# A change to a kernel

A Trainium2 kernel in raw Bass. Each change is traced through the code before it is run; then its result is given, and at the end why.

## The inputs

From the reference program:

~~~python
D_MODEL = 1024
BATCH = 1
SEQ = 1024
DEPTH = 1
ATT_HEADS = 8
HEAD_DIM = 64
D_ATT = ATT_HEADS * HEAD_DIM
Q_BLOCK = 128
ATT_SCALE = HEAD_DIM ** -0.5
FORGET_BIAS_MEAN = 2.0
D_CONV = 256
CONV_WIDTH = 31
POOL_WINDOWS = (2, 4, 8, 16)
N_POOL = len(POOL_WINDOWS)
POOL_GROUP = 64
D_POOL = N_POOL * POOL_GROUP
D_MIX = D_ATT + D_CONV + D_POOL
D_IN = 3 * D_ATT + ATT_HEADS + 2 * D_CONV + D_POOL
D_FF = 2816
FFN_CONV_WIDTH = 3
EPS = 1e-6
NEG = -1e30
DEPTH_2 = 2
CHUNK = 64
N_A_LAYERS = DEPTH_2 // 2
N_B_LAYERS = DEPTH_2 - N_A_LAYERS
RET_HEADS = 8
RET_QK_DIM = D_MODEL // RET_HEADS
RET_V_DIM = 2 * RET_QK_DIM
RET_QK_WIDTH = RET_HEADS * RET_QK_DIM
RET_WIDTH = RET_HEADS * RET_V_DIM
RET_IN_WIDTH = 2 * RET_QK_WIDTH + 2 * RET_WIDTH
DIFF_HEADS = 8
DIFF_HEAD_DIM = D_MODEL // (2 * DIFF_HEADS)
DIFF_V_DIM = 2 * DIFF_HEAD_DIM
DIFF_QK_WIDTH = DIFF_HEADS * 2 * DIFF_HEAD_DIM
DIFF_WIDTH = DIFF_HEADS * DIFF_V_DIM
DIFF_IN_WIDTH = DIFF_QK_WIDTH + DIFF_WIDTH
def setup_inputs(seed=0):
    out = dict(first_inputs(seed))
    for name, value in second_inputs(seed + 1).items():
        if name != "x":
            out[name + "_2"] = value
    return out
def setup_inputs(seed=0):
    import zlib
    import numpy as np
    out = dict(_drawn_inputs(seed))
    spreads = {}
    factors = {'q_norm_g': 7.245,
     'k_norm_g': 6.254,
     'conv_ln_g': 4.063,
     'conv_ln_b': 3.712,
     'post_norm_2': 2.973,
     'kv_norm_2': 3.611,
     'lam_q2_2': 24.224,
     'lam_k2_2': 200.0,
     'sub_norm_b_2': 105.061,
     'lam_k1_2': 3.436}
    for name, (base, spread) in spreads.items():
        noise = np.random.default_rng([zlib.crc32(name.encode()), seed]).standard_normal(out[name].shape)
        drawn = base * np.exp(spread * noise) if base else spread * noise
        out[name] = __import__('jax').numpy.asarray(drawn.astype(out[name].dtype))
    for name, factor in factors.items():
        out[name] = (out[name] * factor).astype(out[name].dtype)
    return out
~~~

## The kernel

This version passes the check below. Parts that the changes do not touch are left out, as marked.

~~~python
from contextlib import ExitStack
import math
import numpy as np
import concourse.bass as bass
from concourse import mybir
from concourse.alu_op_type import AluOpType as ALU
F32 = mybir.dt.float32
F32R = mybir.dt.float32r
BF16 = mybir.dt.bfloat16
ACT = mybir.ActivationFunctionType
AX = mybir.AxisListType.X
P = 128
S = 1024
D = 1024
KT = D // P
# ... lines 16 to 22 left out
FF_TILES = 22
RET_HEADS = 8
DIFF_HEADS = 8
LAMBDA_INIT = 0.8 - 0.6 * math.exp(-0.3 * 1)
UNIT = 2048
# ... lines 28 to 44 left out
U_MIX = 0
# ... lines 46 to 48 left out
UP_FIRST = 4
# ... lines 50 to 54 left out
U_RET = U_DOWN + DOWN_UNITS
U_DIFF = U_RET + 4 * RET_HEADS
U_WOB = U_DIFF + 2 * DIFF_HEADS
U_WOA = U_RET + 4 * (RET_HEADS - 1)
NU = U_WOB + 8
def build(nc, io, counts, stop=None):
    made = {"pe": {}, "act": {}, "dve": {}}
    with ExitStack() as ctx:
# ... lines 63 to 70 left out
        K = 1024
        A = at("A", [P, KT, S], F32, 0)
        HH = at("HH", [P, KT, S], F32R, 32 * K)
        HL = at("HL", [P, KT, S], F32R, 64 * K)
        XR = at("XR", [P, KT, S], F32, 32 * K)
        RAW = at("RAW", [P, UNIT], F32, 96 * K)
        rbx = at("rbx", [P, S], F32, 104 * K)
        WH = [at(f"WH{n}", [P, UNIT], F32R, (112 + 8 * n) * K) for n in range(2)]
        WL = [at(f"WL{n}", [P, UNIT], F32R, (128 + 8 * n) * K) for n in range(2)]
# ... lines 80 to 99 left out
        def work(name, shape, dt, off):
            return at(name, shape, dt, W0 + off)
        def ps(name, cols):
            return ctx.enter_context(nc.psum_tensor(name, [P, cols], F32))
        PB = [ps("PB0", 1024), ps("PB1", 1024)]
# ... lines 105 to 107 left out
        def sem(name):
            return ctx.enter_context(nc.semaphore(name))
# ... lines 110 to 117 stand in the diff
        x_in = [sem(f"x_in{n}") for n in range(KT)]
        con_in = sem("con_in")
        tabs = sem("tabs")
        spilled = sem("spilled")
        reloaded = sem("reloaded")
        w_in = [sem(f"w_in{n}") for n in range(KT // 2)]
        x_again = [sem(f"x_again{n}") for n in range(4)]
        stored = sem("stored")
        conv_taps = sem("conv_taps")
        pooled = sem("pooled")
        swapped = sem("swapped")
# ... lines 129 to 132 left out
        summed = sem("summed")
        x_out = [sem(f"x_out{n}") for n in range(4)]
        x_back = sem("x_back")
        u_out = [sem("u_out0"), sem("u_out1")]
# ... lines 137 to 141 left out
        def p_(name, n=0, m=None):
            a, k = PAR[name]
            return par[:, a + n:a + n + (k - n if m is None else m)]
# ... lines 145 to 168 left out
            def mark(self, name):
                assert name not in self.names, name
                self.names[name] = len(self.names) + 1
                return 1
        def at_mark(x, other, name, i=None):
            got = counts.get(other, {}).get(x.phase)
            if got is None:
                return 1
            base, per, names = got
            return base + names[name] if i is None else i * per + (base + names[name])
        def done_in(other, phase, name):
            got = counts.get(other, {}).get(phase)
            return got[0] + got[2][name] if got else 1
# ... lines 182 to 191 left out
        def mm3(pe, out, wh, wl, xh, xl, start, stop):
            first = pe.e.matmul(out, wh, xh, start=start, stop=False)
# ... lines 194 to 206 left out
        def dense(pe, out, slot, tile, xh, xl, name, nk=KT, koff=0, kstride=P, toff=1024,
                  woff=0, start=True, stop=True):
            last = None
            for h in range(2):
                for k in range(nk):
# ... lines 212 to 214 left out
                    last, first = mm3(pe, out[:, h * HALF:(h + 1) * HALF],
# ... lines 216 to 225 left out
        def dense_unit(pe, outs, slot, xh, xl, names, order=range(KT), each=None, begun=False, step=None):
            order = list(order)
            for k in order:
                if pe.tiles_of:
                    pe.e.wait_ge(dve_done, tile_ready(pe, k))
                for tile in range(2):
                    for h in range(2):
                        c = tile * 1024 + k * P
                        last, first = mm3(pe, outs[tile][:, h * HALF:(h + 1) * HALF],
# ... lines 235 to 248 left out
        def warm(pe, bank, n, cols=HALF):
# ... lines 250 to 265 left out
        def norm1_pe(pe, ph):
# ... lines 267 to 282 left out
            for k in first_tiles():
                for tile in range(2):
                    for h in range(2):
                        c = tile * 1024 + k * P
                        last, first = mm3(pe, PB[tile][:, h * HALF:(h + 1) * HALF],
# ... lines 288 to 296 left out
        def norm1_act(act, ph):
# ... lines 298 to 300 left out
            for c in range(KT // 2):
                e.wait_ge(w_in[c], 16)
                ins = e.activation(first_chunk(WH[0], c), first_chunk(RAW, c), ACT.Copy)
# ... lines 304 to 318 left out
        def norm1_dve(dve, ph):
# ... lines 320 to 348 left out
            def low(k):
                e.wait_ge(act_done, at_mark(dve, "act", f"hi{k}"))
                e.tensor_tensor(HL[:, k, :], A[:, k, :], HH[:, k, :].bitcast(F32), ALU.subtract).then_inc(
                    dve_done, dve.mark(f"lo{k}"))
# ... lines 353 to 398 left out
        FIRST_BANKS = [PB[m // 2][:, half_of(m % 2)] for m in range(4)] + [TB[0], TB[1], OB[0], OB[1]]
        TOKEN_BANKS = [tuple(PB[0][:, half_of(b)] for b in range(2)), tuple(PB[1][:, half_of(b)] for b in range(2)),
# ... lines 401 to 456 left out
            def store(a, b):
                e.wait_ge(dve_done, at_mark(act, "dve", f"add{b - 1}_0"))
                e.dma_start(io["out"].rearrange("(k p) s -> p k s", p=P)[:, a:b, :],
                            A[:, a:b, half_of(0)]).then_inc(stored, 16)
# ... lines 461 to 569 left out
        OUT_BANKS = [PB[0], PB[1], TBB, OBB] * 2
# ... lines 571 to 605 left out
        def out_dve(dve, ph, u0, add, nth=0):
# ... lines 607 to 784 left out
        DB, AO = OB[1], OB[0]
# ... lines 786 to 825 left out
        def project(pe, part, i, u0, ahead, freed, bank=DB, begun=False):
# ... lines 827 to 993 left out
        def norm_half_act(act, x, h, i, bank=DB):
# ... lines 995 to 1015 left out
        def rope_half_act(act, x, h, i, bank=DB, first=False):
            act.e.wait_ge(pe_done, at_mark(act, "pe", f"D{x}{h}", i))
            act.e.activation(rope_buffers(x, h, i, first)[0], bank[:, :], ACT.Copy).then_inc(act_done, act.mark(f"raw{x}{h}"))
        def rope_half_dve(dve, x, h, i, first=False):
# ... lines 1020 to 1031 left out
        def value_half_act(act, h, i, bank=DB):
# ... lines 1033 to 1379 left out
        def first_norms_act(act):
            e = act.e
            def half(n):
                x, h = FIRST[n]
                e.wait_ge(pe_done, at_mark(act, "pe", f"D{x}{h}"))
                bank = PB["qk".index(x)][:, h * HALF:(h + 1) * HALF]
# ... lines 1386 to 1445 left out
        def taps(dve, js):
            for d in js:
                wd = p_("dw", CONV_W - 1 - d, 1)
                if d == 0:
                    ins = dve.e.tensor_scalar(cacc[:, 0, :], hc[:, 0, :], wd, p_("dwb", 0, 1), ALU.mult, ALU.add)
                else:
                    dve.e.wait_ge(dve_done, done_in("dve", *tap_before[0]))
                    ins = dve.e.scalar_tensor_tensor(cacc[:, 0, d:], hc[:, 0, 0:S - d], wd, cacc[:, 0, d:],
# ... lines 1454 to 1573 left out
        def att_dve(dve, ph):
# ... lines 1575 to 1594 left out
            for g in range(2):
                cols = slice(g * HALF, (g + 1) * HALF)
                dve.e.wait_ge(act_done, at_mark(dve, "act", f"hi{k}_{g}"))
                dve.e.tensor_tensor(HL[:, k, cols], oT[:, cols], HH[:, k, cols].bitcast(F32),
                                    ALU.subtract).then_inc(dve_done, dve.mark(f"lo{k}_0" if g == 0 else f"lo{k}"))
            conv_out_dve(dve)
# ... lines 1601 to 1606 stand in the diff
        XH += [at(f"XH{p}", [P, 4, HALF], F32R, (32 + 8 * (p - 3)) * K) for p in range(3, 7)]
        XL += [at(f"XL{p}", [P, 4, HALF], F32R, (64 + 8 * (p - 3)) * K) for p in range(3, 7)]
        XF += [at(f"XF{p}", [P, 4, HALF], F32, (64 + 8 * (p - 3)) * K) for p in range(3, 7)]
        G0 = work("G0", [P, S], F32, 0)
        V0 = work("V0", [P, S], F32, 4 * K)
        G = at("G", [P, 2, S], F32, 0)
        V = at("V", [P, 2, S], F32, 8 * K)
        m2 = at("m2", [P, 2, HALF], F32, 16 * K)
        qb = at("qb", [P, 2, HALF], F32, 20 * K)
        rb = at("rb", [P, 2, HALF], F32, 24 * K)
        UP_PHASES = ("ffn_up0", "ffn_up", "ffn_up_last")
        UP_LOOPS = (FF_TILES - UP_FIRST) // 2 - 2
        GATE, VAL = (PB[0], TBB), (PB[1], OBB)
        QUARTERS = {"11": (0, 0), "12": (0, 1), "21": (1, 0), "22": (1, 1)}
        PIECES = [("21", ALU.add, "22"), ("11", ALU.add, "12"), ("11", ALU.add, "22"), ("21", ALU.subtract, "11"),
                  ("22",), ("11",), ("12", ALU.subtract, "22")]
# ... lines 1623 to 1629 stand in the diff
        def x_quarter(name):
            k, h = QUARTERS[name]
            return A[:, 4 * k:4 * k + 4, h * HALF:(h + 1) * HALF]
        def piece(part, p):
            return part[p // 4][:, p % 4 * HALF:(p % 4 + 1) * HALF]
        def bank(j, n):
            return ((VAL, 0), (GATE, 1), (GATE, 0), (VAL, 1))[n][0][j][:, half_of(((0, 1, 0, 1))[n])]
        def up_at(other, t, name):
            it = (t - UP_FIRST) // 2
            ph, i = (UP_PHASES[0], 0) if it == 0 else (UP_PHASES[1], it - 1) if it <= UP_LOOPS else (UP_PHASES[2], 0)
            got = counts.get(other, {}).get(ph)
            return got[0] + i * got[1] + got[2][name] if got else 1
# ... lines 1642 to 1647 left out
        def counted(x, i, each, n):
            it = {UP_PHASES[0]: 0, UP_PHASES[1]: 1, UP_PHASES[2]: UP_LOOPS + 1}[x.phase]
            return it * each + n if i is None else i * each + (it * each + n)
# ... lines 1651 to 1666 left out
        def tag(j):
            return f"{j - UP_FIRST + 2}" if j >= UP_FIRST - 2 else f"first{j}"
# ... lines 1669 to 1680 left out
        def up_pe(pe, ph):
            def product(p, j, n, i):
                if j:
                    pe.e.wait_ge(dve_done, at_mark(pe, "dve", f"w{p}_0", i))
                else:
                    pe.e.wait_ge(dve_done, at_prev(pe, "dve", f"w{p}_1", i))
                    if ph == UP_PHASES[0]:
                        pe.e.wait_ge(dve_done, done_in("dve", "ffn_first", f"x{p}"))
                for k in range(4):
                    c = slice(p % 4 * HALF + k * P, p % 4 * HALF + (k + 1) * P)
                    wh, wl = WH[p // 4][:, c], WL[p // 4][:, c]
                    pe.e.matmul(bank(j, n), wh, XH[p][:, k, :], start=p < 4 and k == 0, stop=False, skip_group_check=True)
                    pe.e.matmul(bank(j, n), wh, XL[p][:, k, :], start=False, stop=False, skip_group_check=True)
                    mm = pe.e.matmul(bank(j, n), wl, XH[p][:, k, :], start=False, stop=k == 3, skip_group_check=True)
                mm.then_inc(pe_done, pe.mark(f"M{p}_{j}"))
            def body(i):
                for j in range(2):
                    pe.e.wait_ge(dve_done, at_prev(pe, "dve", f"cv_{j}", i))
                    pe.e.wait_ge(dve_done, at_prev(pe, "dve", f"cg_{j}", i))
                    product(0, j, 0, i)
# ... lines 1701 to 1711 stand in the diff
            if p == 0:
# ... lines 1713 to 1722 stand in the diff
                                XH[p][:, :, :].bitcast(F32), ALU.subtract).then_inc(dve_done, dve.mark(f"x{p}"))
        def piece_high(act, p, j, t):
            source = piece(WLF, p) if len(PIECES[p]) == 3 else raw_quarter(t % 2, PIECES[p][0])
            act.e.activation(piece(WH, p), source, ACT.Copy).then_inc(act_done, act.mark(f"wh{p}_{j}"))
        def piece_low(dve, p, j, t, i):
            dve.e.wait_ge(act_done, at_mark(dve, "act", f"wh{p}_{j}", i))
            source = piece(WLF, p) if len(PIECES[p]) == 3 else raw_quarter(t % 2, PIECES[p][0])
            dve.e.tensor_tensor(piece(WL, p), source, piece(WH, p).bitcast(F32), ALU.subtract).then_inc(
                dve_done, dve.mark(f"w{p}_{j}"))
# ... lines 1732 to 1740 left out
        def up_first_act(act):
# ... lines 1742 to 1746 left out
            def gate_value(j):
# ... lines 1748 to 1752 left out
                e.activation(V0[:, :], VAL[j % 2][:, :], ACT.Copy, scale=tap(act, j, 1, 2, None)).then_inc(
                    act_done, act.mark(f"av_{tag(j)}"))
            def silu(j):
                e.wait_ge(dve_done, at_mark(act, "dve", f"cg_{tag(j)}"))
                e.activation(G0[:, :], G0[:, :], ACT.Silu).then_inc(act_done, act.mark(f"si_{tag(j)}"))
            for p in range(3):
                mix_high(act, p)
            for j in range(3):
                gate_value(j)
                silu(j)
# ... lines 1763 to 1778 stand in the diff
            low_part(dve, U_FFN + 1)
            e.wait_ge(act_done, at_mark(dve, "act", "root"))
            for k in range(KT):
                if k % 2 == 0:
                    e.wait_ge(x_out[k // 2], 16)
                e.scalar_tensor_tensor(A[:, k, :], A[:, k, :], p_("norm2", k, 1), rbx[:, :],
                                       ALU.mult, ALU.mult).then_inc(dve_done, dve.mark(f"t{k}"))
            def scaled(j):
                for x, part in (("g", GATE), ("v", VAL)):
                    e.wait_ge(pe_done, at_mark(dve, "pe", f"{x}{j}"))
                    e.tensor_tensor(part[j % 2][:, :], part[j % 2][:, :], rbx[:, :], ALU.mult).then_inc(
                        dve_done, dve.mark(f"s{x}{j}"))
# ... lines 1791 to 1793 left out
            def product(j):
                e.wait_ge(act_done, at_mark(dve, "act", f"si_{tag(j)}"))
                e.wait_ge(dve_done, at_mark(dve, "dve", f"cv_{tag(j)}"))
                e.tensor_tensor(V0[:, :], G0[:, :], V0[:, :], ALU.mult).then_inc(dve_done, dve.mark(f"mu_{tag(j)}"))
# ... lines 1798 to 1801 left out
            product(0)
            mix_low(dve, 2)
            low_part(dve, U_FFN + 2)
            scaled(1)
            taps_of(1)
            product(1)
            low_part(dve, U_FFN + 3)
# ... lines 1809 to 1826 stand in the diff
        def up_pool(pool, high):
            def mixed(p):
                a, op, b = MIXES[p]
                for k in range(4):
                    ins = pool.tensor_tensor(XF[p][:, k, :], x_quarter(a)[:, k, :], x_quarter(b)[:, k, :], op)
                ins.then_inc(summed, 1)
            pool.wait_ge(dve_done, done_in("dve", "ffn_first", "t7"))
            mixed(2)
            for n in (U_FFN + 2, U_FFN + 3):
                high(n, 0, io["units"][n:n + 1])
            pool.wait_ge(raw_up[0], 16)
# ... lines 1838 to 1844 stand in the diff
            for t in range(UP_FIRST + 1, FF_TILES):
                pool.wait_ge(raw_up[t % 2], 16 * ((t - UP_FIRST) // 2 + 1))
                for p in (0, 1, 2, 3, 6):
                    pool.wait_ge(pe_done, up_at("pe", t - 1, f"M{p}_{(t - 1) % 2}"))
# ... lines 1849 to 1870 stand in the diff
                            tile_high(act, 0, k)
                        down_high(act, 0)
                    e.wait_ge(dve_done, at_mark(act, "dve", f"b4_{j}", i))
                    e.wait_ge(u_out[j], counted(act, i, 16, 8 * UP_FIRST))
                    e.activation(carry[:, 2 * j:2 * j + 1], epsc[:, 0:1], ACT.Copy)
                    e.activation(V[:, j, :], VAL[j][:, :], ACT.Copy, scale=tap(act, j, 1, 2, i)).then_inc(
# ... lines 1877 to 1879 left out
                    e.activation(G[:, j, :], GATE[j][:, :], ACT.Copy, scale=tap(act, j, 0, 2, i)).then_inc(
                        act_done, act.mark(f"ag_{j}"))
                    if build:
                        high(6)
                    e.wait_ge(dve_done, at_mark(act, "dve", f"cg_{j}", i))
                    e.activation(G[:, j, :], G[:, j, :], ACT.Silu).then_inc(act_done, act.mark(f"si_{j}"))
            in_phase(act, ph, body)
        def up_dve(dve, ph):
            e = dve.e
# ... lines 1889 to 1894 stand in the diff
                            piece_low(dve, p, j, j + 1, i)
                        elif p < 4:
# ... lines 1897 to 1918 stand in the diff
                        low(3)
                    combined("b4", 5, "ra", bank(j, 3), bank(j, 1), r, ALU.add)
                    if build:
                        low(5)
                    else:
                        down_low(dve, 0)
                    combined("c11", 6, "u", bank(j, 2), bank(j, 2), q, ALU.add)
# ... lines 1926 to 1932 left out
                    e.wait_ge(dve_done, at_mark(dve, "dve", f"cv_{j}", i))
                    e.tensor_tensor(V[:, j, :], G[:, j, :], V[:, j, :], ALU.mult).then_inc(
                        dve_done, dve.mark(f"mu_{j}"))
            in_phase(dve, ph, body)
        def down_at(part, k):
            off = W0 + (16 + 4 * k) * K if k < 6 else (32 + 4 * (k - 6)) * K
            return at(f"U{part}{k}", [P, HALF], F32R, off + (0 if part == "H" else 2 * K))
# ... lines 1940 to 1946 stand in the diff
        def tile_mark(other, name, h, k):
            if h == 0 and k < 4:
                return done_in(other, UP_PHASES[2], f"{name}{h}_{k}")
            return done_in(other, "ffn_last", f"{name}{h}_{k}")
        def tile_high(act, h, k):
# ... lines 1952 to 1955 left out
            else:
                act.e.wait_ge(pe_done, up_at("pe", FF_TILES - 1, "M2_1" if k < 6 else "M6_1"))
# ... lines 1958 to 1973 left out
        def down_pe(pe):
# ... lines 1975 to 1977 left out
            for n, (h, m, k) in enumerate(DOWN_SEQ):
# ... lines 1979 to 1992 left out
                mm, first = mm3(pe, DOWN_BANKS[m], WH[slot][:, c:c + P], WL[slot][:, c:c + P],
# ... lines 1994 to 2003 left out
        def down_act(act):
            e = act.e
            act.start("ffn_last", "ffn_up_last")
            for u in range(DOWN_UNITS):
# ... lines 2008 to 2011 left out
                if u == 1:
                    e.wait_ge(dve_done, up_at("dve", FF_TILES - 1, "mu_1"))
                    for n in range(2):
                        e.wait_ge(u_out[n], 16 * (FF_TILES // 2))
                    e.dma_start(A[:, :, :], io["xf"].rearrange("(k p) s -> p k s", p=P)).then_inc(x_back, 16)
                if 6 <= u < 12:
# ... lines 2018 to 2025 stand in the diff
                    square(act, 4 + (u - 18) // 2)
            square(act, 6)
            for k in range(KT):
                e.wait_ge(dve_done, at_mark(act, "dve", f"y1_{k}"))
                e.wait_ge(pe_done, at_mark(act, "pe", f"e{k}"))
                e.activation(HH[:, k, :], A[:, k, :], ACT.Copy, scale=p_("pre_a", k, 1)).then_inc(
# ... lines 2032 to 2039 left out
        def down_dve(dve):
# ... lines 2041 to 2048 left out
            for u in range(DOWN_UNITS):
# ... lines 2050 to 2055 left out
                        tile_low(dve, 1, k)
                if u in (5, 11, 16):
                    for m in range(4, 8) if u == 11 else range(4):
# ... lines 2059 to 2066 stand in the diff
            for k in range(3, KT - 1):
                gained_low(dve, k, "pre_a")
            output(1, 7)
            gained_low(dve, KT - 1, "pre_a")
        def ffn_sp(sp):
            def up(t):
                source = io["ups"][t - UP_FIRST] if t < FF_TILES else io["units"][U_DOWN + t - FF_TILES]
                sp.dma_start(RAWS[t % 2][:, :], source).then_inc(raw_up[t % 2], 16)
            def store(t, source, mark):
                sp.wait_ge(dve_done, mark)
                sp.dma_start(io["ub"][t], source).then_inc(u_out[t % 2], 16)
            def tile(n):
# ... lines 2079 to 2083 left out
                if n in (0, FF_TILES - 2):
                    for j in range(2):
                        sp.wait_ge(u_out[j], 16 * (FF_TILES // 2 - (n == 0)))
                sp.dma_start(us_in[n % 8][:, :], io["ub"][k][:, half_of(h)]).then_inc(u_in[n % 8], 16)
            for j in range(UP_FIRST - 1):
                if j == 2:
                    sp.wait_ge(unit_split, U_DOWN)
                    up(UP_FIRST)
                store(j, V0[:, :], done_in("dve", "ffn_first", f"mu_{tag(j)}"))
            sp.wait_ge(dve_done, done_in("dve", "ffn_first", "sv3"))
            up(UP_FIRST + 1)
# ... lines 2095 to 2107 stand in the diff
                        tile(n)
            for u in range(DOWN_UNITS):
                if u + 2 < DOWN_UNITS:
                    sp.wait_ge(unit_split, U_DOWN + u + 1)
# ... lines 2112 to 2122 left out
                    for k in range(8 + 4 * (u - 6), min(12 + 4 * (u - 6), FF_TILES)):
                        tile(FF_TILES + k)
        def gained_low(dve, k, gain):
# ... lines 2126 to 2149 stand in the diff
        kt = work("kt", [P, NB, P], F32, 12 * K)
        tmpr = work("tmpr", [P, S], F32, 12 * K)
# ... lines 2152 to 2159 left out
        BLOCK_BANKS = [OB[0], OB[1], TB[0], TB[1]]
# ... lines 2161 to 2177 left out
        def ret_pe(pe, ph):
# ... lines 2179 to 2194 left out
            def block(b, slot, part):
                tokens = slice(b * P, (b + 1) * P)
                for n in range(4):
                    k, w = 4 * part + n, slice(n * HALF, (n + 1) * HALF)
                    mm, first = mm3(pe, BLOCK_BANKS[b % 4][:, :], HH[:, k, tokens], HL[:, k, tokens],
# ... lines 2200 to 2205 left out
            def out_tile(m, h, slot, i):
                who, name = out_before(m, h, i is None)
                pe.e.wait_ge(act_done if who == "act" else dve_done, at_mark(pe, who, name, i))
                for f in range(2):
                    c = f * 1024 + m * P
                    mm, first = mm3(pe, out_bank(m, h, i is None), WH[slot][:, c:c + P], WL[slot][:, c:c + P],
# ... lines 2212 to 2358 left out
        def ret_end_dve(dve, u0, output):
# ... lines 2360 to 2366 left out
            def low(k, h):
                e.wait_ge(act_done, done_in("act", tiles_in(k, h), f"nh{k}_{h}"))
                e.tensor_tensor(HL[:, k, cols_of(h)], A[:, k, cols_of(h)], HH[:, k, cols_of(h)].bitcast(F32),
                                ALU.subtract).then_inc(dve_done, dve.mark(f"nl{k}_{h}"))
# ... lines 2371 to 2414 left out
            def high(h, i):
                for f in range(2):
                    act.e.wait_ge(pe_done, at_mark(act, "pe", f"ot{f}_{h}", i))
                    e.activation(yH[h][:, f, :], PB[0][:, cols_of(f)], ACT.Copy).then_inc(
                        act_done, act.mark(f"yh{f}_{h}"))
# ... lines 2420 to 2469 left out
        def ret_dve(dve, ph):
# ... lines 2471 to 2473 left out
            def variances(h, i):
                bank, blocks = PB[h], slice(4 * h, 4 * h + 4)
# ... lines 2476 to 2486 left out
            def normed(h, i):
                bank, blocks = PB[h], slice(4 * h, 4 * h + 4)
# ... lines 2489 to 2502 left out
            def low(h, i):
                for f in range(2):
                    dve.e.wait_ge(act_done, at_mark(dve, "act", f"yh{f}_{h}", i))
                    e.tensor_tensor(yL[h][:, f, :], PB[0][:, cols_of(f)], yH[h][:, f, :].bitcast(F32),
                                    ALU.subtract).then_inc(dve_done, dve.mark(f"yl{f}_{h}"))
            def states(first, after, i):
                dve.e.wait_ge(pe_done, at_mark(dve, "pe", f"U{first // 4}", i))
                for c in range(first, after):
                    u = PB[c // 4][:, (c % 4) * 256:(c % 4 + 1) * 256]
                    if c == 0:
                        ins = e.tensor_copy(st[:, 0, :], u)
                    else:
                        dve.e.wait_ge(dve_done, at_mark(dve, "dve", f"st{c}", i))
                        ins = e.scalar_tensor_tensor(st[:, c, :], st[:, c - 1, :], ret(4, i), u, ALU.mult, ALU.add)
# ... lines 2517 to 2654 left out
        def _(sp):
# ... lines 2656 to 2662 left out
            def load(n, m, source):
                sp.wait_ge(unit_split, m * 2 + n)
                sp.dma_start(RAW[:, :], source.rearrange("u p n -> p (u n)")).then_inc(raw_full[n % 2], 16)
# ... lines 2666 to 2671 left out
            def swaps(i, parts):
                for x, h in parts:
                    sp.wait_ge(act_done, at_mark(steps, "act", f"raw{x}{h}", i))
                    raw, turned = rope_buffers(x, h, i, i is None)
                    for a in range(4):
                        b = a ^ 1
                        sp.dma_start(turned[32 * a:32 * a + 32, :], raw[32 * b:32 * b + 32, :]).then_inc(
                            swapped if i is not None else swapped_first[2 * "qk".index(x) + h], 16)
            plain(1, 0)
            with sp.Fori(0, (U_DOWN - 2) // 2) as m:
                plain(2, m)
                plain(3, m)
            ffn_sp(sp)
# ... lines 2685 to 2692 stand in the diff
            swaps(None, (("q", 0), ("k", 0)))
            gained(U_DIFF + 2, 0)
            swaps(None, (("q", 1), ("k", 1)))
            steps.phase = "diff"
            with sp.Fori(0, DIFF_HEADS - 2) as i:
                gained(U_DIFF + 3, i)
                swaps(i, FIRST)
                gained(U_DIFF + 4, i)
# ... lines 2701 to 2705 left out
        def _(pool):
            def high(n, m, source):
                if n >= 2:
                    pool.wait_ge(unit_begun, m * 2 + n)
                pool.dma_start(WH[n % 2][:, :], source.rearrange("u p n -> p (u n)")).then_inc(hi_full[n % 2], 16)
# ... lines 2711 to 2717 left out
            def product(n):
                d, c, a, b = CONV_PIECES[n]
                weight = p_("dw", CONV_W * c + CONV_W - 1 - d, 1)
                if d == 0:
                    pool.wait_ge(dve_done, done_in("dve", "mix", f"hc{c}"))
                    ins = pool.tensor_scalar(cacc[:, c, a:b], hc[:, c, a:b], weight, p_("dwb", c, 1), ALU.mult, ALU.add)
                else:
                    if n >= 4:
                        pool.wait_ge(conv_taps, ended["sum", n - 2])
                    ins = pool.tensor_tensor(prod[:, n % 2, 0:b - a], hc[:, c, a - d:b - d],
                                             weight.to_broadcast([P, b - a]), ALU.mult)
                ins.then_inc(conv_taps, 1)
                ended["product", n] = len(ended) + 1
# ... lines 2731 to 2747 left out
            product(0)
            at_piece = 0
            for n, upto in ((5, 6), (6, 10), (7, 20), (8, 36), (9, 48), (10, 64), (11, 78), (None, len(CONV_PIECES))):
# ... lines 2751 to 2753 left out
                    pool.wait_ge(act_done, done_in("act", "mix", "kept"))
                if n is not None:
# ... lines 2756 to 2762 stand in the diff
                    pool.wait_ge(ffn_sums, k - 1)
                pool.tensor_tensor(sqn[:, 0, :], sqn[:, 0, :], sqn[:, 1 + (k - 1) % 3, :], ALU.add).then_inc(ffn_sums, 1)
            for k in range(1, KT - 1):
                add_square(k)
            for n in (U_RET, U_RET + 1):
                high(n, 0, io["units"][n:n + 1])
            add_square(KT - 1)
            high(U_RET + 2, 0, io["units"][U_RET + 2:U_RET + 3])
            pool.wait_ge(spilled, 16)
# ... lines 2772 to 2779 stand in the diff
            run(U_WOB, NU)
        @block.tensor
# ... lines 2782 to 2884 left out
def lay_out(x):
# ... lines 2886 to 2894 left out
    put("pre_b", tiles(x["pre_norm_2"][1]))
    put("post_a", tiles(x["post_norm_2"][0]))
    put("post_b", tiles(x["post_norm_2"][1]))
    put("kvn", tiles(x["kv_norm_2"]))
# ... lines 2899 to 2909 left out
    units = np.zeros((NU, P, UNIT), np.float32)
# ... lines 2911 to 2956 left out
def program(new, arrays, stop=None):
    counts = {}
    for _ in range(2):
        nc = new("TRN2", target_bir_lowering=False, num_devices=1)
        io = {n: nc.dram_tensor(n, a.shape, F32, kind="ExternalInput").ap() for n, a in arrays.items()}
        io["out"] = nc.dram_tensor("out", (D, HALF), F32, kind="ExternalOutput").ap()
        io["tok"] = nc.dram_tensor("tok", (HALF, D), F32, kind="ExternalOutput").ap()
        io["xf"] = nc.dram_tensor("xf", (D, S), F32, kind="Internal").ap()
        io["ub"] = nc.dram_tensor("ub", (FF_TILES, P, S), F32, kind="Internal").ap()
        io["xs"] = nc.dram_tensor("xs", (D, S), F32, kind="Internal").ap()
        io["gu"] = nc.dram_tensor("gu", (2 * DIFF_HEADS, P, UNIT), F32, kind="Internal").ap()
        counts = build(nc, io, counts, stop)
    return nc
def kernel(**inputs):
# ... lines 2971 to 2974 left out
    par, units, ups = lay_out(x)
# ... lines 2976 to 2980 left out
~~~

## The check

Each version is built for the chip and then run in the instruction-level simulator with its race detector on. The run must end, and the outputs must be finite and agree with the reference within bounds. A version can fail by a data race, a semaphore race, a deadlock, NaN or inf, wrong values, a read of memory that it has not written, or a refusal by the build. The simulator fills memory that was never written with NaN and refuses most reads of bytes that still belong to an earlier tile.

## Change 1, to the kernel above

~~~diff
--- before.py
+++ after.py
@@ -110,8 +110,8 @@
         pe_done, act_done, dve_done = sem("pe_done"), sem("act_done"), sem("dve_done")
         raw_full = [sem("raw_full0"), sem("raw_full1")]
         hi_full = [sem("hi_full0"), sem("hi_full1")]
-        gain_in = [sem("gain_in0"), sem("gain_in1")]
-        gain_out = [sem("gain_out0"), sem("gain_out1")]
+        gain_in = sem("gain_in")
+        gain_out = sem("gain_out")
         unit_split = sem("unit_split")
         unit_begun = sem("unit_begun")
         loaded = sem("loaded")
@@ -1601,6 +1601,7 @@
         RAW1 = at("RAW1", [P, UNIT], F32, 104 * K)
         RAWS = [RAW, RAW1]
         WLF = [at(f"WLF{n}", [P, UNIT], F32, (128 + 8 * n) * K) for n in range(2)]
+        gs = work("gs", [P, UNIT], F32, 0)
         XH = [work(f"XH{p}", [P, 4, HALF], F32R, (8 + 16 * p) * K) for p in range(3)]
         XL = [work(f"XL{p}", [P, 4, HALF], F32R, (16 + 16 * p) * K) for p in range(3)]
         XF = [work(f"XF{p}", [P, 4, HALF], F32, (16 + 16 * p) * K) for p in range(3)]
@@ -1623,7 +1624,7 @@
         MIXES = [("11",), ("22",), ("11", ALU.add, "22"), ("11", ALU.add, "12"), ("21", ALU.subtract, "11"),
                  ("12", ALU.subtract, "22"), ("21", ALU.add, "22")]
         SUM_OF = {0: 1, 1: 2, 2: 3, 3: 4, 6: 5}
-        FIRST_SUMS = {"x2": 1, "p0": 2, "p1": 3, "p2": 4, "p3": 5, "x3": 6, "x4": 7, "x5": 8, "x6": 9, "p6": 10}
+        FIRST_SUMS = {"x2": 1, "p0": 2, "p1": 3, "p2": 4, "p3": 5, "x4": 6, "x6": 7, "p6": 8}
         def raw_quarter(t, name):
             r, c = QUARTERS[name]
             return RAWS[t][:, r * 1024 + c * HALF:r * 1024 + (c + 1) * HALF]
@@ -1701,11 +1702,15 @@
                     product(1, j, 1, i)
                     product(2, j, 2, i)
                     product(3, j, 3, i)
-                    pe.e.wait_ge(act_done, at_mark(pe, "act", f"m2_{j}", i))
+                    first = ph == UP_PHASES[0] and j == 0
+                    pe.e.wait_ge(act_done, done_in("act", "ffn_first", "m2_f") if first
+                                 else at_mark(pe, "act", f"m2_{j}", i))
                     product(4, j, 0, i)
-                    pe.e.wait_ge(dve_done, at_mark(pe, "dve", f"q_{j}", i))
+                    pe.e.wait_ge(dve_done, done_in("dve", "ffn_first", "q_f") if first
+                                 else at_mark(pe, "dve", f"q_{j}", i))
                     product(5, j, 1, i)
-                    pe.e.wait_ge(dve_done, at_mark(pe, "dve", f"r_{j}", i))
+                    pe.e.wait_ge(dve_done, done_in("dve", "ffn_first", "r_f") if first
+                                 else at_mark(pe, "dve", f"r_{j}", i))
                     product(6, j, 2, i)
             in_phase(pe, ph, body)
         def mix_high(act, p):
@@ -1713,10 +1718,16 @@
                 act.e.wait_ge(dve_done, at_mark(act, "dve", "t3"))
             elif p == 1:
                 act.e.wait_ge(dve_done, at_mark(act, "dve", "t7"))
+            elif p in (3, 5):
+                act.e.wait_ge(dve_done, at_mark(act, "dve", f"xs{p}"))
             else:
                 act.e.wait_ge(summed, FIRST_SUMS[f"x{p}"])
             act.e.activation(XH[p][:, :, :], x_quarter(MIXES[p][0]) if p < 2 else XF[p][:, :, :], ACT.Copy).then_inc(
                 act_done, act.mark(f"xh{p}"))
+        def mix_sum(dve, p, name):
+            a, op, b = MIXES[p]
+            dve.e.wait_ge(pe_done, at_mark(dve, "pe", name))
+            dve.e.tensor_tensor(XF[p][:, :, :], x_quarter(a), x_quarter(b), op).then_inc(dve_done, dve.mark(f"xs{p}"))
         def mix_low(dve, p):
             dve.e.wait_ge(act_done, at_mark(dve, "act", f"xh{p}"))
             dve.e.tensor_tensor(XL[p][:, :, :], x_quarter(MIXES[p][0]) if p < 2 else XF[p][:, :, :],
@@ -1763,16 +1774,20 @@
             for p in range(4):
                 e.wait_ge(summed, FIRST_SUMS[f"p{p}"])
                 piece_high(act, p, 1, UP_FIRST)
-            for p in (3, 4, 5):
-                mix_high(act, p)
+            mix_high(act, 3)
+            mix_high(act, 4)
             e.wait_ge(pe_done, at_mark(act, "pe", "v3"))
             for p in (4, 5):
                 piece_high(act, p, 1, UP_FIRST)
+            mix_high(act, 5)
             gate_value(3)
+            e.wait_ge(dve_done, at_mark(act, "dve", "x1"))
+            e.wait_ge(summed, FIRST_SUMS["x6"])
+            e.wait_ge(pe_done, done_in("pe", UP_PHASES[0], "M0_0"))
+            e.activation(m2[:, 0, :], bank(0, 0), ACT.Copy).then_inc(act_done, act.mark("m2_f"))
             mix_high(act, 6)
             e.wait_ge(summed, FIRST_SUMS["p6"])
             piece_high(act, 6, 1, UP_FIRST)
-            silu(3)
         def up_first_dve(dve):
             e = dve.e
             dve.start("ffn_first")
@@ -1809,18 +1824,28 @@
             scaled(2)
             taps_of(2)
             product(2)
+            mix_sum(dve, 3, "h1")
             for p in range(4):
                 piece_low(dve, p, 1, UP_FIRST, None)
+            mix_sum(dve, 5, "h5")
             mix_low(dve, 3)
+            scaled(3)
             mix_low(dve, 4)
-            mix_low(dve, 5)
-            scaled(3)
             for p in (4, 5):
                 piece_low(dve, p, 1, UP_FIRST, None)
+            mix_low(dve, 5)
+            def combined(name, product, before, out, b, op):
+                e.wait_ge(pe_done, done_in("pe", UP_PHASES[0], f"M{product}_0"))
+                if before:
+                    e.wait_ge(dve_done, at_mark(dve, "dve", before))
+                e.tensor_tensor(out, bank(0, product), b, op).then_inc(dve_done, dve.mark(name))
+            e.wait_ge(act_done, at_mark(dve, "act", "m2_f"))
+            combined("q_f", 1, None, qb[:, 0, :], m2[:, 0, :], ALU.add)
+            mix_low(dve, 6)
+            combined("r_f", 2, "q_f", rb[:, 0, :], qb[:, 0, :], ALU.subtract)
+            piece_low(dve, 6, 1, UP_FIRST, None)
+            combined("ra_f", 3, "r_f", rb[:, 0, :], rb[:, 0, :], ALU.add)
             taps_of(3)
-            mix_low(dve, 6)
-            piece_low(dve, 6, 1, UP_FIRST, None)
-            product(3)
         def piece_sum(pool, p, t):
             a, op, b = PIECES[p]
             pool.tensor_tensor(piece(WLF, p), raw_quarter(t % 2, a), raw_quarter(t % 2, b), op).then_inc(summed, 1)
@@ -1838,7 +1863,7 @@
             pool.wait_ge(pe_done, done_in("pe", "ffn_first", "v2"))
             for p in range(4):
                 piece_sum(pool, p, UP_FIRST)
-            for p, name in ((3, "h1"), (4, "h3"), (5, "h5"), (6, "v3")):
+            for p, name in ((4, "h3"), (6, "v3")):
                 pool.wait_ge(pe_done, done_in("pe", "ffn_first", name))
                 mixed(p)
             piece_sum(pool, 6, UP_FIRST)
@@ -1849,22 +1874,34 @@
                     piece_sum(pool, p, t)
         def up_act(act, ph):
             e = act.e
+            def gain_unit(j, i):
+                e.wait_ge(gain_in, counted(act, i, 32, 16 * j))
+                for n in range(2 * KT):
+                    part = gs[:, n * P:(n + 1) * P]
+                    ins = e.activation(part, part, ACT.Copy, scale=p_(("pre_b", "kvn")[n // KT], n % KT, 1))
+                ins.then_inc(act_done, act.mark(f"gain_{j}"))
             def body(i):
                 for j in range(2):
                     build = not (ph == UP_PHASES[2] and j)
+                    first = ph == UP_PHASES[0] and j == 0
                     def high(p):
                         if p in SUM_OF:
-                            e.wait_ge(summed, counted(act, i, 10, 10 + 5 * j + SUM_OF[p]))
+                            e.wait_ge(summed, counted(act, i, 10, FIRST_SUMS["p6"] + 5 * j + SUM_OF[p]))
                         else:
                             e.wait_ge(pe_done, at_mark(act, "pe", f"M{p}_{j}", i))
                         piece_high(act, p, j, j + 1)
-                    if ph == UP_PHASES[0] and j == 0:
-                        e.wait_ge(summed, FIRST_SUMS["x6"])
-                        e.wait_ge(dve_done, done_in("dve", "ffn_first", "x1"))
-                    e.wait_ge(pe_done, at_mark(act, "pe", f"M0_{j}", i))
-                    e.activation(m2[:, j, :], bank(j, 0), ACT.Copy).then_inc(act_done, act.mark(f"m2_{j}"))
+                    if not first:
+                        e.wait_ge(pe_done, at_mark(act, "pe", f"M0_{j}", i))
+                        e.activation(m2[:, j, :], bank(j, 0), ACT.Copy).then_inc(act_done, act.mark(f"m2_{j}"))
                     if build:
-                        for p in range(6):
+                        for p in range(3):
+                            high(p)
+                        if first:
+                            e.wait_ge(dve_done, done_in("dve", "ffn_first", f"cg_{tag(UP_FIRST - 1)}"))
+                            e.activation(G0[:, :], G0[:, :], ACT.Silu).then_inc(act_done, act.mark("si_f"))
+                        else:
+                            gain_unit(j, i)
+                        for p in range(3, 6):
                             high(p)
                     else:
                         for k in range(4):
@@ -1889,6 +1926,7 @@
             def body(i):
                 for j in range(2):
                     build = not (ph == UP_PHASES[2] and j)
+                    first = ph == UP_PHASES[0] and j == 0
                     q, r = qb[:, j, :], rb[:, j, :]
                     def low(p):
                         if build:
@@ -1897,22 +1935,30 @@
                             tile_low(dve, 0, p)
                     def combined(name, product, before, out, a, b, op):
                         e.wait_ge(pe_done, at_mark(dve, "pe", f"M{product}_{j}", i))
-                        if before:
+                        if before and first and before != "u":
+                            e.wait_ge(dve_done, done_in("dve", "ffn_first", f"{before}_f"))
+                        elif before:
                             e.wait_ge(dve_done, at_mark(dve, "dve", f"{before}_{j}", i))
                         e.tensor_tensor(out, a, b, op).then_inc(dve_done, dve.mark(f"{name}_{j}"))
-                    if build:
-                        low(0)
-                    e.wait_ge(act_done, at_mark(dve, "act", f"m2_{j}", i))
-                    combined("q", 1, None, q, bank(j, 1), m2[:, j, :], ALU.add)
-                    if build:
-                        low(1)
-                    combined("r", 2, "q", r, bank(j, 2), q, ALU.subtract)
-                    if build:
-                        low(2)
-                    combined("ra", 3, "r", r, bank(j, 3), r, ALU.add)
-                    low(3 if build else 0)
-                    if not build:
-                        low(1)
+                    if first:
+                        for p in range(4):
+                            low(p)
+                        e.wait_ge(act_done, at_mark(dve, "act", "si_f"))
+                        e.tensor_tensor(V0[:, :], G0[:, :], V0[:, :], ALU.mult).then_inc(dve_done, dve.mark("mu_f"))
+                    else:
+                        if build:
+                            low(0)
+                        e.wait_ge(act_done, at_mark(dve, "act", f"m2_{j}", i))
+                        combined("q", 1, None, q, bank(j, 1), m2[:, j, :], ALU.add)
+                        if build:
+                            low(1)
+                        combined("r", 2, "q", r, bank(j, 2), q, ALU.subtract)
+                        if build:
+                            low(2)
+                        combined("ra", 3, "r", r, bank(j, 3), r, ALU.add)
+                        low(3 if build else 0)
+                        if not build:
+                            low(1)
                     combined("u", 4, "q", q, bank(j, 0), q, ALU.subtract)
                     low(4 if build else 2)
                     if not build:
@@ -1940,7 +1986,6 @@
         UDH = [down_at("H", k) for k in range(FF_TILES)]
         UDL = [down_at("L", k) for k in range(FF_TILES)]
         us_in = [work(f"us_in{n}", [P, HALF], F32, (40 + 2 * n) * K) for n in range(8)]
-        gs = [work("gs0", [P, UNIT], F32, 0), work("gs1", [P, UNIT], F32, 8 * K)]
         sqr = work("sqr", [P, 4, S], F32, 28 * K)
         DOWN_BANKS = [PB[0][:, half_of(0)], PB[0][:, half_of(1)], PB[1][:, half_of(0)], PB[1][:, half_of(1)],
                       TB[0], TB[1], OB[0], OB[1]]
@@ -2018,8 +2063,7 @@
                     for k in range(4 * (u - 6), min(4 * (u - 6) + 4, FF_TILES)):
                         tile_high(act, 1, k)
                 if u == 16:
-                    for n in range(2):
-                        e.wait_ge(gain_out[n], 16 * DIFF_HEADS)
+                    e.wait_ge(gain_out, 32 * DIFF_HEADS)
                     for k in range(4):
                         square(act, k)
                 if u in (18, 20):
@@ -2059,8 +2103,6 @@
                         output(u // 12, m)
                 if u in (17, 19, 20):
                     output(1, {17: 4, 19: 5, 20: 6}[u])
-                if u < 2 * DIFF_HEADS:
-                    gain_unit(dve, u)
             for k in range(3):
                 gained_low(dve, k, "pre_a")
             low_part(dve, U_RET)
@@ -2095,13 +2137,22 @@
             sp.wait_ge(summed, FIRST_SUMS["p6"])
             sp.wait_ge(dve_done, done_in("dve", "ffn_first", "w5_1"))
             up(UP_FIRST + 2)
-            store(UP_FIRST - 1, V0[:, :], done_in("dve", "ffn_first", f"mu_{tag(UP_FIRST - 1)}"))
+            store(UP_FIRST - 1, V0[:, :], done_in("dve", UP_PHASES[0], "mu_f"))
             for t in range(UP_FIRST, FF_TILES):
-                j = t % 2
+                j, r = t % 2, t - UP_FIRST - 1
+                if 0 <= r < 2 * DIFF_HEADS:
+                    sp.wait_ge(act_done, up_at("act", t, f"gain_{j}"))
+                    sp.dma_start(io["gu"][r], gs[:, :]).then_inc(gain_out, 16)
                 if t < FF_TILES - 1:
-                    sp.wait_ge(summed, 10 + 5 * (t + 1 - UP_FIRST))
+                    sp.wait_ge(summed, FIRST_SUMS["p6"] + 5 * (t + 1 - UP_FIRST))
                     sp.wait_ge(dve_done, up_at("dve", t, f"w5_{j}"))
                     up(t + 3)
+                if r + 1 < 2 * DIFF_HEADS:
+                    if t == UP_FIRST:
+                        sp.wait_ge(u_out[(t - 1) % 2], 16 * (t // 2))
+                    else:
+                        sp.wait_ge(gain_out, 16 * (r + 1))
+                    sp.dma_start(gs[:, :], io["units"][U_DIFF + r + 1]).then_inc(gain_in, 16)
                 store(t, V[:, j, :], up_at("dve", t, f"mu_{j}"))
                 if t == FF_TILES - 2:
                     for n in range(12):
@@ -2126,24 +2177,6 @@
             dve.e.wait_ge(act_done, at_mark(dve, "act", f"hi{k}"))
             dve.e.scalar_tensor_tensor(HL[:, k, :], A[:, k, :], p_(gain, k, 1), HH[:, k, :].bitcast(F32),
                                        ALU.mult, ALU.subtract).then_inc(dve_done, dve.mark(f"lo{k}"))
-        def gains_pool(pool):
-            def load(r):
-                pool.dma_start(gs[r % 2][:, :], io["units"][U_DIFF + r]).then_inc(gain_in[r % 2], 16)
-            pool.wait_ge(pe_done, up_at("pe", FF_TILES - 1, "M0_1"))
-            load(0)
-            load(1)
-            for r in range(2 * DIFF_HEADS):
-                pool.wait_ge(dve_done, done_in("dve", "ffn_last", f"gain{r}1"))
-                pool.dma_start(io["gu"][r], gs[r % 2][:, :]).then_inc(gain_out[r % 2], 16)
-                if r + 2 < 2 * DIFF_HEADS:
-                    pool.wait_ge(gain_out[r % 2], 16 * (r // 2 + 1))
-                    load(r + 2)
-        def gain_unit(dve, r):
-            dve.e.wait_ge(gain_in[r % 2], 16 * (r // 2 + 1))
-            for j in range(2):
-                part = gs[r % 2][:, j * 1024:(j + 1) * 1024].rearrange("p (k n) -> p k n", k=KT)
-                dve.e.tensor_tensor(part, part, p_(("pre_b", "kvn")[j]).unsqueeze(2).to_broadcast([P, KT, P]),
-                                    ALU.mult).then_inc(dve_done, dve.mark(f"gain{r}{j}"))
         rq = work("rq", [P, S], F32, 0)
         rk = work("rk", [P, S], F32, 4 * K)
         SM = work("SM", [P, NB, P], F32, 8 * K)
@@ -2685,8 +2718,7 @@
             with sp.Fori(0, (U_DIFF - U_RET) // 2) as m:
                 plain(U_RET, m)
                 plain(U_RET + 1, m)
-            for n in range(2):
-                sp.wait_ge(gain_out[n], 16 * DIFF_HEADS)
+            sp.wait_ge(gain_out, 32 * DIFF_HEADS)
             for n in range(2):
                 gained(U_DIFF + n, 0)
             steps.phase = "diff_first"
@@ -2756,7 +2788,6 @@
                     high(n, 0, io["units"][n:n + 1])
             run(12, U_FFN + 2)
             up_pool(pool, high)
-            gains_pool(pool)
             def add_square(k):
                 pool.wait_ge(act_done, done_in("act", "ffn_last", f"sq{k}"))
                 if k > 1:
@@ -2772,8 +2803,7 @@
             for k in range(KT):
                 pool.memset(A[:, k, :], 0.0).then_inc(cleared, 1)
             run(U_RET + 3, U_DIFF)
-            for n in range(2):
-                pool.wait_ge(gain_out[n], 16 * DIFF_HEADS)
+            pool.wait_ge(gain_out, 32 * DIFF_HEADS)
             with pool.Fori(0, DIFF_HEADS) as m:
                 for u in range(2):
                     high(U_DIFF + u, m, io["gu"][bass.ds(m * 2 + u, 1)])
~~~

### Trace

1. Hunks in order.
- `gain_in` and `gain_out` become single semaphores.
- `gs` becomes one 8 KiB buffer at W0+0.
- `FIRST_SUMS` is renumbered: x4=6, x6=7, p6=8.
- PE in phase `ffn_up0`, j=0, waits on `m2_f`, `q_f`, `r_f`.
- `mix_high` for p=3,5 waits on DVE marks `xs3`, `xs5`, which the new `mix_sum` produces.
- ACT's first phase gains `m2_f` and loses `silu(3)`.
- DVE's first phase gains the two sums and `q_f`, `r_f`, `ra_f`, and loses `product(3)`.
- Pool's changed loop mixes only p=4,6.
- `up_act` gains `gain_unit` and `si_f`; `up_dve` gains `mu_f`.
- SP loads and stores `gs`. `gains_pool` and the DVE `gain_unit` go, and the `gain_out` waits become 256.

2. Pool count. x2 is 1, p0..p3 are 2..5, then mixed(4)=6, mixed(6)=7, piece_sum(6)=8. This equals the table. Tile t=5 adds 9..13. ACT at j=0 waits for 8+0+`SUM_OF`, so 9..13; at j=1 it waits for 14..18. For t=4, SP waits for 8+5=13, the last sum of t=5. A middle trip (it=4, j=0) starts at 8+40+1=49, and after t=12 pool has made 8+40=48. These agree.

3. Gain count. `UP_LOOPS` is 9-2=7, so t=4,5 are phase 0, t=6..19 the loop, t=20,21 the last. `r=t-5`.
- At t=4 SP loads r=0, so `gain_in` reaches 16. ACT at t=5 waits `counted(...,32,16)`=16.
- At t=6 (it=1, j=0) it waits for 32, the load made at t=5.
- At t=20 (it=8) it waits for 256, the sixteenth load.
- At t=21 `build` is false and r=16, so nothing is stored or awaited.
Marks `gain_1` (phase 0), both (loop) and `gain_0` (last) cover every `up_at`. There are 16 stores, so `gain_out` ends at 256 = `32 * DIFF_HEADS`.

4. Can a shared DMA semaphore be met by parts of two transfers? Load r+1 follows `wait_ge(gain_out, 16*(r+1))`, and store r follows `gain_{j}`, which follows the full `gain_in`. Only one load or one store of `gs` is in flight, so the Trainium skill's DMA warning about two DMAs sharing a semaphore is not met.

5. The `gs` bytes: W0+0..8K covers G0 (0..4K) and V0 (4..8K). The first load waits `u_out[1] >= 16*(4//2)=32`, the stores of tiles 1 and 3; no other store on `u_out[1]` is issued before it. Store 3 waits `mu_f`, the last reader of G0 and V0. XH0 begins at W0+8K and `down_at` at W0+16K. No overlap with printed live buffers.

6. Gain arithmetic. The old form multiplied column group k of half j by `pre_b` or `kvn`. The new n runs over 16 slices of 128: n//8 picks the gain, n%8 its column. Same values. The sixteen in-place ACT slices are disjoint, and ACT is a FIFO with the increment on the last. A `[P,1]` scale on an SBUF Copy is legal.

7. Early m2/qb/rb against A. A occupies 0..32K. m2[:,0] is 16..18K = A[:,4,half 0], qb[:,0] is A[:,5,half 0], rb[:,0] is A[:,6,half 0]. All lie in quarter "21", read by MIXES 4 and 6 on pool. Before `m2_f` ACT waits x6=7, which includes x4. DVE writes qb only after waiting `m2_f`. Quarter "22", still needed for xs5, is half 1 and untouched. m2[:,1] comes in phase 0, after ACT has waited xs5 in `mix_high(5)`, and x1 and x6. Closed.

8. `mix_sum` destinations. XF3 is 64..72K = HL k 0,1 after h1; XF5 is 80..88K = HL k 4,5 after h5. The names are those pool used. `mix_low(3)` reads XF3 after xh3, which follows xs3; the RAW through ACT is ordered. The same holds for p=5.

9. PE banks. Product 4 accumulates into bank(0,0) after `m2_f` read it, product 5 into bank 1 after `q_f`, product 6 into bank 2 after `r_f`. The operations agree: q = bank1+m2, r = bank2-q, ra = bank3+r. Later `u` and `b4` wait `q_f` and `ra_f`; `c11` uses `u_0`, handled by the `before != "u"` test. Tile 3 work sits in GATE[1]/VAL[1], other banks.

10. Deadlock walk, first phase.
- DVE `mix_sum(3)` needs h1 only. ACT `mix_high(3)` follows it. DVE `piece_low` 0..3 needs wh, which ACT issues before `mix_high(3)`.
- ACT `mix_high(5)` needs xs5, which DVE issues before `mix_low(3)`. DVE `scaled(3)` needs g3 and v3.
- ACT `m2_f` needs M0_0, thus w0_1, x0 and tile 2's taps; `tag(2)` is "0", `tag(3)` is "1", so tile 3's taps are presumably not demanded at j=0 (`at_prev` is left out).
- DVE `mix_low(6)` needs xh6, which follows `m2_f`. `piece_low(6)` needs p6. M3_0 needs x3, already issued.
No cycle.

11. Deadlock walk, phase 0. Pool for t=5 waits M0_0..M6_0. These need `q_f`, `r_f`, w4_1, w5_1, w6_1, x6, all in `ffn_first`. ACT silu needs cg_1 from `taps_of(3)`. DVE low 0..3 then `si_f` are in ACT's order, low(3) needing high(3) after the silu. SP `store(3)` needs `mu_f`. `gain_unit` at t=5 needs the t=4 load, which follows w5_0 and `store(3)`; neither needs ACT's pass at t=5. No cycle.

12. `mu_f` drops the old `wait_ge(dve_done, cv_{tag})`. Is V0's last tap ordered before the product? `si_f` follows ACT's wait on cg_1. If `taps_of` issues cv before cg, that wait covers it. If cg comes first, nothing printed brings cv_1 back to DVE before the product; only four DVE `piece_low` instructions separate write and read. The body of `taps_of` is left out. The Trainium skill says a same-engine RAW needs a semaphore, though one intervening DVE op removed the stale read when measured. This stays open, leaning toward closed.

13. Waits that went with `gains_pool`: later pool work waits its own `sq{k}`; readers of `gu` on SP and pool wait 256. ACT at u=16 waits 256. Whether `at_prev` names the removed `mu_1` or `si_1` is left out; the printed V write uses `u_out`.

14. Forecast. Counts, aliases, banks and queue order all hold in the printed lines. The riskiest new access is the early m2/qb/rb write over A, closed by ACT's wait on `FIRST_SUMS["x6"]`. The residual risk is V0 in `mu_f`, a possible race. A pass is expected.

Verdict before the run: it passes the check (chance of passing: 71 in 100).

### Result

The version failed with a data race.

~~~text
RaceCondition: Single-core race (core 0)
READ(V0_156) without proper synchronization with prior op WRITE(V0_156) which is DVE instruction #469, but this READ is only synchronized with DVE instructions through #468.
Prior Instruction I-10927 : DVE TensorScalarPtr wait:S[dve_done]>=445 out=[dt.float32@V0_156_set+2:[[1024, 128], [1, 1022]]] in=[dt.float32@OBB_set:[[1024, 128], [1, 1022]], dt.float32@par_60_set+188:[[266, 128], [1, 1]], dt.float32@V0_156_set+2:[[1024, 128], [1, 1022]]] op0=AluOpType.mult reverse0=False op1=AluOpType.add reverse1=False apply_transpose=False is_tensor_scalar_addr=False is_scalar_tensor_tensor=True is_tensor_tensor_scan=False negate_second_output=False  update:S[dve_done]++1
Current Instruction I-10937 : DVE TensorTensor wait:S[act_done]>=292 out=[dt.float32@V0_156_set:[[1024, 128], [1, 1024]]] in=[dt.float32@G0_155_set:[[1024, 128], [1, 1024]], dt.float32@V0_156_set:[[1024, 128], [1, 1024]]] op=AluOpType.mult  update:S[dve_done]++1
~~~

## Trying a fix

Step 12 names it: DVE #469 is the last tap into `V0`, and the `mu_f` multiply waits only for `act_done>=292`, `si_f`, which does not vouch for #469. The repair restores product(3)'s `cv_1` wait at the moved reader, the only printed multiply missing it.

~~~diff
--- before.py
+++ after.py
@@ -1945,4 +1945,5 @@
                             low(p)
                         e.wait_ge(act_done, at_mark(dve, "act", "si_f"))
+                        e.wait_ge(dve_done, done_in("dve", "ffn_first", f"cv_{tag(UP_FIRST - 1)}"))
                         e.tensor_tensor(V0[:, :], G0[:, :], V0[:, :], ALU.mult).then_inc(dve_done, dve.mark("mu_f"))
                     else:
~~~

`tag(3)` is "1", so the new wait asks for the `cv_1` mark made by `taps_of(3)`, which stands earlier in DVE's own order. It covers #469 and cannot block, adds no increment and moves no count. The remaining risk is a second fault that the race hid, in the reused `gs` bytes, the early sums over `A`, or left-out helpers; the traced counts and orders make that less likely. Chance of passing: 82 in 100.

The patched version passed the check.

The run confirms the repair: with the wait on `cv_1` the check finds no race, and no second fault shows. It was not run on a chip. The patch cures the fault, since the `mu_f` multiply now waits for the last tap on `V0`, and it takes back nothing of the change but the loss of that wait.

## Why change 1 failed

The rule comes from the message: a DVE read needs a wait or an explicit drain that covers the earlier DVE write, and queue order does not count. Before the change, `product(3)` supplied it with `wait_ge(dve_done, at_mark(dve, "dve", f"cv_{tag(j)}"))`.

On a chip, the VectorE page also says that same-engine read-after-write is unsafe without a semaphore, but it measured that one intervening DVE op removes the stale read. Four `low(p)` subtractions lie between here. By that measurement likely only the checker objects, though it is no guarantee, and no chip run was made.

The trace in hindsight. Step 12 reached the exact place but went wrong in "leaning toward closed". The chip's measured tolerance for an intervening op was allowed to stand in for the check's rule, and a favourable tap order was given weight.

Printed code pointed the other way. `product(j)` waits for both `si_` and `cv_`, and the end of `up_dve`'s body also waits for `cv_{j}` before its own multiply of `G` by `V`. Since `silu(j)` already waits for `cg_`, a separate `cv_` wait in `product(j)` would be needless if the gate tap came last.

Step 14 then ranked the early `m2`/`qb`/`rb` write as riskiest, although step 7 had closed it with a line and step 12 had closed nothing. The patched version keeps those early writes as they were and passes.

To carry over. When an instruction moves from a helper into another phase, list every wait the helper made and find each one's replacement. A wait through another engine covers the reader's own queue only up to the latest mark that engine had waited for, directly or through other engines, not a later write.
